# A change to a kernel

A Trainium2 kernel in Tile. Each change is traced through the code before it is run; then its result is given, and at the end why.

## The inputs

From the reference program:

~~~python
D_MODEL = 1024
BATCH = 1
SEQ = 512
DEPTH = 2
MIX_WIDTH = D_MODEL // 2
N_BRANCH = 3
NORM_EPS = 1e-6
SGU_GROUPS = 4
SGU_CHUNK = 128
SGU_WIDTH = MIX_WIDTH
SGU_GROUP_DIM = SGU_WIDTH // SGU_GROUPS
SWA_HEADS = 8
SWA_KV_HEADS = 2
SWA_HEAD_DIM = MIX_WIDTH // SWA_HEADS
SWA_GROUP = SWA_HEADS // SWA_KV_HEADS
WINDOW = 128
ROPE_THETA = 500000.0
ROPE_DIM = SWA_HEAD_DIM // 4
DN_HEADS = 4
DN_HEAD_DIM = MIX_WIDTH // DN_HEADS
DN_CONV = 4
DN_CHUNK = 64
D_FF = ((8 * D_MODEL // 3 + 255) // 256) * 256
IN_WIDTHS = (SGU_WIDTH, SGU_WIDTH,
             SWA_HEADS * SWA_HEAD_DIM, SWA_KV_HEADS * SWA_HEAD_DIM, SWA_KV_HEADS * SWA_HEAD_DIM,
             3 * MIX_WIDTH, MIX_WIDTH, DN_HEADS, DN_HEADS,
             N_BRANCH * D_MODEL)
IN_COLS = sum(IN_WIDTHS)
kernel_name = 'hybrid_gated_parallel_mixers'
_first_inputs = setup_inputs
~~~

The reference program's inputs, by name, type and shape:

~~~text
x: float32 [1, 512, 1024]
positions: int32 [1, 512]
attn_norm: float32 [2, 1024]
w_in: float32 [2, 1024, 6920]
sgu_ln_g: float32 [2, 512]
sgu_ln_b: float32 [2, 512]
sgu_w: float32 [2, 4, 128, 128]
sgu_b: float32 [2, 4, 128]
attn_sinks: float32 [2, 8]
dn_conv_w: float32 [2, 4, 1536]
dn_a_log: float32 [2, 4]
dn_dt_bias: float32 [2, 4]
dn_norm: float32 [2, 128]
w_branch: float32 [2, 3, 512, 1024]
w_out: float32 [2, 1024, 1024]
ffn_norm: float32 [2, 1024]
w_gate_up: float32 [2, 1024, 5632]
w_down: float32 [2, 2816, 1024]
final_norm: float32 [1024]
~~~

## The kernel

This version passes the check below.

~~~python
import math
from contextlib import ExitStack
import numpy as np
import concourse.bass as bass
import concourse.tile as tile
from concourse import mybir
from concourse._compat import with_exitstack
F32 = mybir.dt.float32
F32R = mybir.dt.float32r
I32 = mybir.dt.int32
AF = mybir.ActivationFunctionType
ALU = mybir.AluOpType
PE = mybir.EngineType.PE
AX = mybir.AxisListType
P = 128
T = 512
NCH = T // P
D = 1024
KT = D // P
DEPTH = 2
FF = 2816
KF = FF // P
EPS = 1e-6
HEAD_PERM = [0, 4, 1, 5, 2, 6, 3, 7]
LEVELS = [16, 32]
CI_QKV, CI_U, CI_Q, CI_V, CI_Z, CI_G = 0, 12, 16, 20, 24, 28
N_CI = 52
N_PAGES = 37
N_ROT = 8
N_PG2 = 12
def f32_bits(v, bits):
    m, e = math.frexp(v)
    return math.ldexp(round(m * (1 << bits)), e - bits)
@with_exitstack
def hybrid_kernel(ctx, tc, x0, pos, wi, wkv, wb, wo, wg, wd, gn, convw, lng, lnb, sguw, sgub,
                  sinks, alog, dtb, dnn, out, depth=DEPTH, dbg=None):
    nc = tc.nc
    PSUM = bass.MemoryType.PSUM
    dbg = dbg or {}
    const = ctx.enter_context(tc.tile_pool(name="const", bufs=1))
    lay = ctx.enter_context(tc.tile_pool(name="lay", bufs=1))
    base = ctx.enter_context(tc.tile_pool(name="base", bufs=1))
    wst = ctx.enter_context(tc.tile_pool(name="wst", bufs=3))
    psum = ctx.enter_context(tc.tile_pool(name="psum", bufs=4, space=PSUM))
    dram = ctx.enter_context(tc.tile_pool(name="dram", bufs=1, space=bass.MemoryType.DRAM))
    pages = ctx.enter_context(tc.tile_pool(name="pages", bufs=N_PAGES))
    uid = [0]
    def nm(s):
        uid[0] += 1
        return f"{s}_{uid[0]}"
    def pgf(shape, name):
        return pages.tile(shape, F32, tag="pg", name=nm(name))
    def rot(name):
        return base.tile([P, T], F32, tag="rot", name=nm(name), bufs=N_ROT)
    def pgr(name):
        return pages.tile([P, T], F32R, tag="pg", name=nm(name))
    def mm_bank():
        return psum.tile([P, 512], F32, tag="mm", name=nm("mm"))
    def mx_bank():
        return psum.tile([P, 512], F32, tag="mx", name=nm("mx"))
    def cst(shape, name, dt=F32):
        return const.tile(shape, dt, name=name, tag=name)
    ones = cst([P, P], "ones")
    nc.gpsimd.memset(ones, 1.0)
    def tri(name, pattern, base_, cm, cmp):
        t = cst([P, P], name)
        nc.gpsimd.affine_select(t, ones, pattern=pattern, compare_op=cmp, fill=0.0, base=base_,
                                channel_multiplier=cm)
        return t
    ident = tri("ident", [[1, P]], 0, -1, ALU.is_equal)
    tri_le = tri("tri_le", [[1, P]], 0, -1, ALU.is_ge)
    tri_gt = tri("tri_gt", [[-1, P]], 0, 1, ALU.is_gt)
    blk = {}
    for b in (16, 32, 64):
        t = cst([P, P], f"blk{b}")
        v = t.rearrange("p (n b) -> p n b", b=b)
        nc.gpsimd.affine_select(v, ones.rearrange("p (n b) -> p n b", b=b), pattern=[[-b, P // b], [0, b]],
                                compare_op=ALU.is_ge, fill=0.0, base=0, channel_multiplier=1)
        nc.gpsimd.affine_select(v, v, pattern=[[b, P // b], [0, b]],
                                compare_op=ALU.is_ge, fill=0.0, base=b - 1, channel_multiplier=-1)
        blk[b] = t
    lm = {}
    for b in LEVELS:
        t = cst([P, P], f"lm{b}")
        nc.gpsimd.tensor_tensor(t, blk[2 * b], blk[b], ALU.subtract)
        nc.gpsimd.tensor_tensor(t, t, tri_le, ALU.mult)
        lm[b] = t
    amask = cst([P, 2, P], "amask")
    zer = cst([P, P], "zer")
    nc.gpsimd.memset(zer, 0.0)
    nc.gpsimd.affine_select(amask[:, 0, :], zer, pattern=[[1, P]], compare_op=ALU.is_gt, fill=-1e30, base=0,
                            channel_multiplier=-1)
    nc.gpsimd.affine_select(amask[:, 1, :], zer, pattern=[[-1, P]], compare_op=ALU.is_ge, fill=-1e30, base=0,
                            channel_multiplier=1)
    half = cst([P, 16], "half")
    nc.vector.memset(half, 0.5)
    nhalf = cst([P, 16], "nhalf")
    nc.vector.memset(nhalf, -0.5)
    cosT = cst([P, NCH, 8], "cosT")
    sinT = cst([P, NCH, 8], "sinT")
    def rope_tables():
        with tc.tile_pool(name="rope", bufs=1) as rp:
            pi32 = rp.tile([P, NCH], I32, name="pi32")
            nc.sync.dma_start(pi32, pos)
            pf = rp.tile([P, NCH], F32, name="pf")
            nc.vector.tensor_copy(pf, pi32)
            inv = rp.tile([P, NCH, 8], F32, name="inv")
            for j in range(8):
                nc.vector.memset(inv[:, :, j:j + 1], float(np.float32(500000.0) ** np.float32(-(2 * j) / 16.0)))
            ang = rp.tile([P, NCH, 8], F32, name="ang")
            nc.vector.tensor_tensor(ang, inv, pf.unsqueeze(2).broadcast_to([P, NCH, 8]), ALU.mult)
            magic = 12582912.0
            n = rp.tile([P, NCH, 8], F32, name="n")
            nh = rp.tile([P, NCH, 8], F32, name="nh")
            nc.vector.tensor_scalar(n, ang, 1.0 / (2 * math.pi), magic, ALU.mult, ALU.add)
            nc.vector.tensor_scalar(n, n, magic, None, ALU.subtract)
            nc.vector.tensor_scalar(nh, n, 1.0 / 4096, magic, ALU.mult, ALU.add)
            nc.vector.tensor_scalar(nh, nh, magic, 4096.0, ALU.subtract, ALU.mult)
            nc.vector.tensor_tensor(n, n, nh, ALU.subtract)
            c1 = f32_bits(2 * math.pi, 12)
            c2 = f32_bits(2 * math.pi - c1, 12)
            c3 = 2 * math.pi - c1 - c2
            for c in (c1, c2, c3):
                for m in (nh, n):
                    nc.vector.scalar_tensor_tensor(ang, m, -c, ang, ALU.mult, ALU.add)
            lim = float(np.nextafter(np.float32(math.pi), np.float32(0)))
            nc.vector.tensor_scalar(ang, ang, lim, -lim, ALU.min, ALU.max)
            nc.scalar.activation(sinT, ang, AF.Sin)
            w = rp.tile([P, NCH, 8], F32, name="w")
            nc.vector.tensor_scalar(ang, ang, math.pi / 2, None, ALU.add)
            nc.vector.tensor_scalar(w, ang, math.pi, -2 * math.pi, ALU.is_gt, ALU.mult)
            nc.vector.tensor_tensor(ang, ang, w, ALU.add)
            nc.vector.tensor_scalar(ang, ang, lim, -lim, ALU.min, ALU.max)
            nc.scalar.activation(cosT, ang, AF.Sin)
    def wload(src, n=1024):
        st = wst.tile([P, 1024], F32, tag="st", name=nm("st"))
        hi = wst.tile([P, 1024], F32R, tag="wh", name=nm("wh"))
        lo = wst.tile([P, 1024], F32R, tag="wl", name=nm("wl"))
        nc.sync.dma_start(st[:, :n], src)
        nc.scalar.copy(hi[:, :n], st[:, :n])
        nc.vector.tensor_tensor(lo[:, :n], st[:, :n], hi[:, :n].bitcast(F32), ALU.subtract)
        return hi, lo
    def fm_acc(ps, w, off, xs, first, last):
        wh, wl = w
        for i, (xh, xl) in enumerate(xs):
            sl = slice(off + i * P, off + (i + 1) * P)
            nc.tensor.matmul(ps, lhsT=wh[:, sl], rhs=xh, start=first and i == 0, stop=False)
            nc.tensor.matmul(ps, lhsT=wh[:, sl], rhs=xl, start=False, stop=False)
            nc.tensor.matmul(ps, lhsT=wl[:, sl], rhs=xh, start=False, stop=last and i == len(xs) - 1)
    def fm_tile(src, xs):
        ps = mm_bank()
        fm_acc(ps, wload(src), 0, xs, True, True)
        return ps
    def tm_group(srcs, width, xs):
        banks = [mm_bank() for _ in range(NCH)]
        for j, src in enumerate(srcs):
            wh, wl = wload(src, 2 * width)
            for c in range(NCH):
                tk = slice(c * P, (c + 1) * P)
                for kk in range(2):
                    xh, xl = xs[2 * j + kk]
                    sl = slice(kk * width, (kk + 1) * width)
                    o = banks[c][:, :width]
                    nc.tensor.matmul(o, lhsT=xh[:, tk], rhs=wh[:, sl], start=j == 0 and kk == 0, stop=False)
                    nc.tensor.matmul(o, lhsT=xh[:, tk], rhs=wl[:, sl], start=False, stop=False)
                    nc.tensor.matmul(o, lhsT=xl[:, tk], rhs=wh[:, sl], start=False, stop=j == 3 and kk == 1)
        return banks
    gnt = cst([P, 2 * DEPTH + 1, KT], "gnt")
    nc.sync.dma_start(gnt, gn)
    def split_hl(k):
        return (base.tile([P, T], F32R, tag=f"hH{k}", name=nm("hH")),
                base.tile([P, T], F32R, tag=f"hL{k}", name=nm("hL")))
    class Norm:
        def __init__(self, gi, final=False):
            self.gi = gi
            self.final = final
            self.acc = rot("sqacc")
            self.xs = []
        def add(self, k, xt):
            g = gnt[:, self.gi, k:k + 1]
            if not self.final:
                xh, xl = split_hl(k)
                nc.scalar.activation(xh, xt, AF.Copy, scale=g)
                nc.vector.scalar_tensor_tensor(xl, xt, g, xh.bitcast(F32), ALU.mult, ALU.subtract)
                self.xs.append((xh, xl))
            if k == 0:
                nc.scalar.activation(self.acc, xt, AF.Square)
            else:
                sq = rot("sq")
                nc.scalar.activation(sq, xt, AF.Square)
                nc.gpsimd.tensor_tensor(self.acc, self.acc, sq, ALU.add)
        def finish(self):
            ps = mx_bank()
            for c in range(NCH):
                nc.tensor.matmul(ps[:, c:c + 1], lhsT=self.acc[:, c * P:(c + 1) * P], rhs=ones[:, 0:1],
                                 start=True, stop=True)
            ms = base.tile([P, NCH], F32, tag="ms", name=nm("ms"), bufs=2)
            nc.vector.tensor_scalar(ms, ps[:, :NCH], 1.0 / D, EPS, ALU.mult, ALU.add)
            self.rst = base.tile([P, NCH], F32, tag="rst", name=nm("rst"), bufs=2)
            nc.gpsimd.tensor_tensor(self.rst, ms, nhalf[:, :NCH], ALU.pow)
            dg = rot("dg")
            nc.vector.tensor_tensor(dg.rearrange("p (c t) -> p c t", c=NCH),
                                    ident.unsqueeze(1).broadcast_to([P, NCH, P]),
                                    self.rst.unsqueeze(2).broadcast_to([P, NCH, P]), ALU.mult)
            pr = mx_bank()
            nc.tensor.matmul(pr, lhsT=ones, rhs=dg, start=True, stop=True)
            self.rep = base.tile([P, T], F32, tag="rep", name=nm("rep"))
            nc.vector.tensor_copy(self.rep, pr)
    xscr = dram.tile([KT, P, T], F32, name="xscr")
    def dump(name, ap):
        if name in dbg:
            nc.sync.dma_start(dbg[name], ap)
    def layer(l, norm):
        xs = norm.xs
        rst, rep = norm.rst, norm.rep
        def lp(shape, name, src, pool=lay):
            t = pool.tile(shape, F32, tag=name, name=nm(name))
            nc.sync.dma_start(t, src)
            return t
        cw = lp([P, 12, 4], "cw", convw[l])
        snk = lp([P, 8], "snk", sinks[l])
        al = lp([P, 4], "al", alog[l])
        db = lp([P, 4], "db", dtb[l])
        dn = lp([P, P], "dn", dnn[l])
        wsT = lp([P, 4, P], "wsT", sguw[l])
        bsr = lp([P, 4, P], "bsr", sgub[l])
        nc.gpsimd.tensor_tensor(wsT, wsT, tri_le.unsqueeze(1).broadcast_to([P, 4, P]), ALU.mult)
        nsnk = lay.tile([P, 8], F32, tag="nsnk", name=nm("nsnk"))
        nc.vector.tensor_scalar(nsnk, snk, -1.0, None, ALU.mult)
        rst8 = lay.tile([P, NCH], F32, tag="rst8", name=nm("rst8"))
        nc.vector.tensor_scalar(rst8, rst, 0.125, None, ALU.mult)
        def br_tiles():
            return [pgr("brH") for i in range(4)], [pgr("brL") for i in range(4)]
        kraw = pgf([P, NCH, P], "kraw")
        ba = lay.tile([P, NCH, 8], F32, tag="ba", name=nm("ba"))
        banks = tm_group([wkv[l, j] for j in range(4)], 264, xs)
        vt = pgf([P, NCH, P], "vt")
        for c in range(NCH):
            r = rst[:, c:c + 1]
            nc.scalar.activation(kraw[:, c, :], banks[c][:, 0:128], AF.Copy, scale=r)
            nc.scalar.activation(vt[:, c, :], banks[c][:, 128:256], AF.Copy, scale=r)
            nc.vector.tensor_scalar(ba[:, c, :], banks[c][:, 256:264], r, None, ALU.mult)
        def small(name, n=16, bufs=1):
            return lay.tile([P, n], F32, tag=name, name=nm(name), bufs=bufs)
        def v44(t):
            return t.rearrange("p (c h) -> p c h", h=4)
        bet = small("bet")
        nc.vector.tensor_scalar(v44(bet), ba[:, :, 0:4], -1.0, 80.0, ALU.mult, ALU.min)
        nc.scalar.activation(bet, bet, AF.Exp)
        nc.vector.tensor_scalar(bet, bet, 1.0, None, ALU.add)
        nc.vector.reciprocal(bet, bet)
        sx = small("sx")
        nc.vector.tensor_tensor(v44(sx), ba[:, :, 4:8], db.unsqueeze(1).broadcast_to([P, NCH, 4]), ALU.add)
        se = small("se")
        nc.vector.scalar_tensor_tensor(se, sx, -1.0, sx, ALU.mult, ALU.min)
        nc.scalar.activation(se, se, AF.Exp)
        sz = small("sz")
        nc.vector.tensor_scalar(sz, se, 2.0, None, ALU.add)
        nc.vector.reciprocal(sz, sz)
        nc.vector.tensor_tensor(sz, sz, se, ALU.mult)
        sz2 = small("sz2")
        nc.vector.tensor_tensor(sz2, sz, sz, ALU.mult)
        spl = small("spl")
        nc.vector.tensor_scalar(spl, sz2, 1.0 / 17, None, ALU.mult)
        for kk in (15, 13, 11, 9, 7, 5, 3):
            nc.vector.scalar_tensor_tensor(spl, spl, 1.0 / kk, sz2, ALU.add, ALU.mult)
        nc.vector.scalar_tensor_tensor(spl, spl, 1.0, sz, ALU.add, ALU.mult)
        nc.vector.tensor_scalar(sx, sx, 0.0, None, ALU.max)
        nc.vector.scalar_tensor_tensor(spl, spl, 2.0, sx, ALU.mult, ALU.add)
        ea = small("ea", 4)
        nc.scalar.activation(ea, al, AF.Exp)
        nc.vector.tensor_scalar(ea, ea, -1.0, None, ALU.mult)
        gg = small("gg")
        nc.vector.tensor_tensor(v44(gg), v44(spl), ea.unsqueeze(1).broadcast_to([P, NCH, 4]), ALU.mult)
        pg = mx_bank()
        for i, lt in enumerate((tri_le, tri_gt, ones)):
            nc.tensor.matmul(pg[:, 16 * i:16 * i + 16], lhsT=lt, rhs=gg, start=True, stop=True)
        ex = small("ex", 48)
        nc.scalar.activation(ex, pg[:, :48], AF.Exp)
        egc, ekd, ecd = ex[:, 0:16], ex[:, 16:32], ex[:, 32:48]
        negc = small("negc")
        nc.vector.tensor_scalar(negc, egc, -1.0, None, ALU.mult)
        dump("gg", gg)
        dump("ex", ex)
        dump("bet", bet)
        zg = [pgf([P, T], "zg") for c in range(NCH)]
        def dn_proj(gi):
            qk, vv = [], []
            for hl in range(2):
                h = 2 * gi + hl
                t2 = [pgf([P, T], "dk"), pgf([P, T], "dq")]
                tv = pgf([P, T], "dv")
                for which, dst in ((1, t2[0]), (0, t2[1]), (2, tv)):
                    ti = which * 4 + h
                    ps = fm_tile(wi[l, CI_QKV + ti], xs)
                    pre = rot("pre")
                    nc.vector.tensor_tensor(pre, ps, rep, ALU.mult)
                    cv = rot("cv")
                    nc.vector.tensor_scalar(cv, pre, cw[:, ti, 3:4], None, ALU.mult)
                    for i in (2, 1, 0):
                        n = 3 - i
                        nc.vector.scalar_tensor_tensor(cv[:, n:], pre[:, :T - n], cw[:, ti, i:i + 1], cv[:, n:],
                                                       ALU.mult, ALU.add)
                    nc.scalar.activation(dst, cv, AF.Silu)
                qk.append(t2)
                vv.append(tv)
            return qk, vv
        def dn_group(gi, qk, vv, wk):
            hs = [2 * gi, 2 * gi + 1]
            def wt(shape, name, bufs=1):
                return wk.tile(shape, F32, tag=name, name=nm(name), bufs=bufs)
            def h2(t):
                return t[:, :256].rearrange("p (h i) -> p h i", h=2)
            def bc(m):
                return m.unsqueeze(1).broadcast_to([P, 2, P])
            def colb(t, i):
                return t[:, i:i + 2].unsqueeze(2).broadcast_to([P, 2, P])
            blkscr = dram.tile([8, 16 * 1032], F32, name=nm("blkscr"), tag=f"blkscr{gi}")
            las, kns, fqs = [], [], []
            for c in range(NCH):
                tk = slice(c * P, (c + 1) * P)
                col = [4 * c + h for h in hs]
                pt = mx_bank()
                pq = mx_bank()
                for hl in range(2):
                    nc.tensor.transpose(pt[:, hl * P:(hl + 1) * P], qk[hl][0][:, tk], ident)
                    nc.tensor.transpose(pt[:, 256 + hl * P:256 + (hl + 1) * P], vv[hl][:, tk], ident)
                    nc.tensor.transpose(pq[:, hl * P:(hl + 1) * P], qk[hl][1][:, tk], ident)
                ss = wt([P, 4], "ss", 4)
                jk = wt([P, P], "ojk", 2)
                for hl in range(2):
                    nc.scalar.activation(jk, pt[:, hl * P:(hl + 1) * P], AF.Square, accum_out=ss[:, hl:hl + 1])
                    nc.scalar.activation(jk, pq[:, hl * P:(hl + 1) * P], AF.Square, accum_out=ss[:, 2 + hl:3 + hl])
                nc.vector.tensor_scalar(ss, ss, EPS, None, ALU.add)
                nk = wt([P, 2], "nk", 2)
                nc.gpsimd.tensor_tensor(nk, ss[:, 0:2], half[:, :2], ALU.pow)
                sj = wt([P, 2], "sj", 2)
                nc.vector.reciprocal(sj, ss[:, 0:2])
                nc.vector.tensor_tensor(sj, sj, bet[:, col[0]:col[0] + 2], ALU.mult)
                kds = wt([P, 2], "kds", 2)
                nc.vector.tensor_tensor(kds, sj, ekd[:, col[0]:col[0] + 2], ALU.mult)
                fqs.append(ss)
                kn = pgf([P, 2, 2, P], "kn")
                nc.vector.tensor_tensor(kn[:, 0], pt[:, 0:256].rearrange("p (h d) -> p h d", h=2), colb(kds, 0), ALU.mult)
                nc.vector.tensor_tensor(kn[:, 1], pt[:, 256:512].rearrange("p (h d) -> p h d", h=2), colb(nk, 0), ALU.mult)
                kns.append(kn)
                lg = wt([P, 2, P], "lg", 1)
                pe_ = mx_bank()
                for hl in range(2):
                    nc.gpsimd.tensor_scalar(lg[:, hl, :], tri_gt, gg[:, col[hl]:col[hl] + 1], 1.0, ALU.mult, ALU.mult)
                    nc.tensor.matmul(pe_[:, hl * P:(hl + 1) * P], lhsT=lg[:, hl, :], rhs=tri_le, start=True, stop=True)
                dc = wt([P, 2, P], "dc", 2)
                nc.scalar.activation(dc, h2(pe_), AF.Exp)
                nc.gpsimd.tensor_tensor(dc, dc, bc(tri_le), ALU.mult)
                pgm = mx_bank()
                la = pgf([P, 2, 2, P], "la")
                for hl in range(2):
                    o = pgm[:, hl * 256:(hl + 1) * 256].rearrange("p (a i) -> p a i", a=2)
                    for a in range(2):
                        nc.tensor.matmul(o[:, a, :], lhsT=qk[hl][0][:, tk], rhs=qk[hl][a][:, tk],
                                         start=True, stop=True)
                    nc.vector.scalar_tensor_tensor(la[:, hl], o, sj[:, hl:hl + 1], bc(dc[:, hl, :]),
                                                   ALU.mult, ALU.mult)
                las.append(la)
                nc.gpsimd.dma_start(blkscr[2 * c:2 * c + 2, :P * P].rearrange("h (j i) -> j h i", i=P), la[:, :, 0, :])
            nx = wt([64, 16, 16], "nx")
            nc.gpsimd.dma_start(nx, blkscr.rearrange("m (n r) -> m n r", r=2064)[:, :, 0:2048]
                                .rearrange("m n (j x) -> (m n) j x", x=P)[:, :, 0:16])
            nc.vector.tensor_scalar(nx, nx, -1.0, None, ALU.mult)
            tb = wt([64, 16, 16], "tb")
            nc.gpsimd.memset(tb, 0.0)
            nc.gpsimd.memset(tb.rearrange("p a b -> p (a b)")[:, 0:256:17], 1.0)
            prd = wt([64, 240], "prd")
            for i in range(1, 16):
                v = prd[:, :i * i].rearrange("p (c k) -> p c k", k=i)
                nc.vector.tensor_tensor(v, tb[:, 0:i, 0:i].rearrange("p k c -> p c k"),
                                        nx[:, 0:i, i].unsqueeze(1).broadcast_to([64, i, i]), ALU.mult)
                nc.vector.tensor_reduce(tb[:, i, 0:i], v, axis=AX.X, op=ALU.add)
            ub = wt([64, 16, 16], "ub")
            nc.vector.tensor_copy(ub, tb.rearrange("p i c -> p c i"))
            tcol = []
            for t, n_ in ((tb, "t"), (ub, "u")):
                sc_ = dram.tile([64, 256], F32, name=nm("sc" + n_), tag=f"sc{n_}{gi}")
                nc.gpsimd.dma_start(sc_, t.rearrange("p a b -> p (a b)"))
                cc = wt([P, 8, 16], n_ + "c")
                nc.gpsimd.dma_start(cc, sc_.rearrange("(m n) (i c) -> (n i) m c", n=8, c=16))
                tcol.append(cc)
            S = None
            for c in range(NCH):
                tk = slice(c * P, (c + 1) * P)
                col = [4 * c + h for h in hs]
                la, kn = las[c], kns[c]
                def expand(cc, name):
                    t = wt([P, 2, P], name, 2)
                    for hl in range(2):
                        nc.gpsimd.tensor_tensor(t[:, hl].rearrange("p (n b) -> p n b", b=16),
                                                cc[:, 2 * c + hl, :].unsqueeze(1).broadcast_to([P, 8, 16]),
                                                blk[16].rearrange("p (n b) -> p n b", b=16), ALU.mult)
                    return t
                Tm = expand(tcol[0], "Tm")
                U = expand(tcol[1], "U")
                for b in (16, 32):
                    bm = wt([P, 2, P], "bm", 2)
                    nc.gpsimd.tensor_tensor(bm, la[:, :, 0, :], bc(lm[b]), ALU.mult)
                    py = mx_bank()
                    for hl in range(2):
                        nc.tensor.matmul(py[:, hl * P:(hl + 1) * P], lhsT=bm[:, hl, :], rhs=Tm[:, hl, :],
                                         start=True, stop=True)
                    ys = wt([P, 2, P], "ys", 2)
                    nc.scalar.copy(ys, h2(py))
                    pz = mx_bank()
                    if b == 16:
                        for hl in range(2):
                            nc.tensor.matmul(pz[:, hl * P:(hl + 1) * P], lhsT=U[:, hl, :], rhs=ys[:, hl, :],
                                             start=True, stop=True)
                        nc.vector.tensor_tensor(Tm, Tm, h2(pz), ALU.subtract)
                        U = wt([P, 2, P], "U", 2)
                        for hl in range(2):
                            nc.vector.transpose(U[:, hl, :], Tm[:, hl, :])
                    else:
                        for hl in range(2):
                            nc.tensor.matmul(pz[:, hl * P:(hl + 1) * P], lhsT=ys[:, hl, :], rhs=U[:, hl, :],
                                             start=True, stop=True)
                            nc.tensor.matmul(pz[0:64, 256 + hl * 64:256 + (hl + 1) * 64], lhsT=U[0:64, hl, 0:64],
                                             rhs=ys[0:64, hl, 0:64], start=True, stop=True)
                        nc.vector.tensor_tensor(Tm[0:64, :, 0:64], Tm[0:64, :, 0:64],
                                                pz[0:64, 256:384].rearrange("p (h i) -> p h i", h=2), ALU.subtract)
                        nc.vector.tensor_tensor(U, U, h2(pz), ALU.subtract)
                py = mx_bank()
                for hl in range(2):
                    nc.tensor.matmul(py[64:128, hl * 64:(hl + 1) * 64], lhsT=la[0:64, hl, 0, 64:128],
                                     rhs=Tm[0:64, hl, 0:64], start=True, stop=True)
                ys = wt([P, 2, P], "ys", 2)
                nc.scalar.copy(ys[64:128, :, 0:64], py[64:128, 0:128].rearrange("p (h i) -> p h i", h=2))
                pz = mx_bank()
                for hl in range(2):
                    nc.tensor.matmul(pz[0:64, hl * 64:(hl + 1) * 64], lhsT=ys[64:128, hl, 0:64],
                                     rhs=U[64:128, hl, 64:128], start=True, stop=True)
                nc.vector.tensor_scalar(U[0:64, :, 64:128], pz[0:64, 0:128].rearrange("p (h i) -> p h i", h=2),
                                        -1.0, None, ALU.mult)
                if c == 0 and gi == 0:
                    dump("U", U)
                    dump("la", la)
                if c > 0:
                    pk = mx_bank()
                    x_ = wt([P, 2, P], "x")
                    for hl in range(2):
                        nc.tensor.matmul(pk[:, hl * P:(hl + 1) * P], lhsT=qk[hl][0][:, tk], rhs=S[:, hl, :],
                                         start=True, stop=True)
                    for hl in range(2):
                        nc.vector.scalar_tensor_tensor(x_[:, hl, :], pk[:, hl * P:(hl + 1) * P],
                                                       negc[:, col[hl]:col[hl] + 1], kn[:, 1, hl, :],
                                                       ALU.mult, ALU.add)
                else:
                    x_ = kn[:, 1]
                pY = mx_bank()
                for hl in range(2):
                    nc.tensor.matmul(pY[:, hl * P:(hl + 1) * P], lhsT=U[:, hl, :], rhs=x_[:, hl, :],
                                     start=True, stop=True)
                y = wt([P, 2, P], "y", 1)
                nc.scalar.copy(y, h2(pY))
                Sp = S
                if c < NCH - 1:
                    pS = mx_bank()
                    for hl in range(2):
                        nc.tensor.matmul(pS[:, hl * P:(hl + 1) * P], lhsT=kn[:, 0, hl, :], rhs=y[:, hl, :],
                                         start=True, stop=True)
                    Sn = wt([P, 2, P], "S", 2)
                    if c == 0:
                        nc.vector.tensor_copy(Sn, h2(pS))
                    else:
                        for hl in range(2):
                            nc.vector.scalar_tensor_tensor(Sn[:, hl, :], S[:, hl, :], ecd[:, col[hl]:col[hl] + 1],
                                                           pS[:, hl * P:(hl + 1) * P], ALU.mult, ALU.add)
                    S = Sn
                o_ = wt([P, 2, P], "o", 2)
                if c > 0:
                    pq = mx_bank()
                    for hl in range(2):
                        nc.tensor.matmul(pq[:, hl * P:(hl + 1) * P], lhsT=qk[hl][1][:, tk], rhs=Sp[:, hl, :],
                                         start=True, stop=True)
                    nc.vector.tensor_tensor(o_, h2(pq), colb(egc, col[0]), ALU.mult)
                pa = mx_bank()
                for hl in range(2):
                    nc.tensor.matmul(pa[:, hl * P:(hl + 1) * P], lhsT=la[:, hl, 1, :], rhs=y[:, hl, :],
                                     start=True, stop=True)
                if c > 0:
                    nc.vector.tensor_tensor(o_, h2(pa), o_, ALU.add)
                else:
                    nc.scalar.copy(o_, h2(pa))
                ms = wt([P, 2], "oms", 2)
                jk = wt([P, P], "ojk", 2)
                for hl in range(2):
                    nc.scalar.activation(jk, o_[:, hl, :], AF.Square, accum_out=ms[:, hl:hl + 1])
                f = wt([P, 2], "of", 2)
                nc.vector.tensor_scalar(ms, ms, 1.0 / P, None, ALU.mult)
                nc.vector.scalar_tensor_tensor(f, fqs[c][:, 2:4], P * EPS, ms, ALU.mult, ALU.add)
                nc.gpsimd.tensor_tensor(f, f, nhalf[:, :2], ALU.pow)
                for hl in range(2):
                    zh = zg[c][:, hs[hl] * P:(hs[hl] + 1) * P]
                    nc.vector.scalar_tensor_tensor(zh, o_[:, hl, :], f[:, hl:hl + 1], zh, ALU.mult, ALU.mult)
        def sgu(aH, aL):
            lg_ = pgf([P, T], "lng")
            lb_ = pgf([P, T], "lnb")
            nc.sync.dma_start(lg_, lng[l])
            nc.sync.dma_start(lb_, lnb[l])
            banks = tm_group([wi[l, CI_V + j] for j in range(4)], 512, xs)
            vns = []
            for c in range(NCH):
                gv = pgf([P, T], "gv")
                nc.scalar.activation(gv, banks[c], AF.Gelu_apprx_tanh, scale=rst[:, c:c + 1])
                vns.append(gv)
            us = []
            for m in range(4):
                ps = fm_tile(wi[l, CI_U + m], xs)
                u = pgf([P, T], "u")
                nc.vector.tensor_tensor(u, ps, rep, ALU.mult)
                nc.scalar.activation(u, u, AF.Gelu_apprx_tanh)
                us.append(u)
            for c in range(NCH):
                gv = vns[c]
                st6 = lay.tile([P, 6], F32, tag="st6", name=nm("st6"), bufs=2)
                nc.vector.bn_stats(st6, gv)
                mv = lay.tile([P, 2], F32, tag="mv", name=nm("mv"), bufs=2)
                nc.vector.bn_aggr(mv, st6)
                rs = lay.tile([P, 1], F32, tag="rs", name=nm("rs"), bufs=2)
                nc.vector.tensor_scalar(rs, mv[:, 1:2], EPS, None, ALU.add)
                nc.gpsimd.tensor_tensor(rs, rs, nhalf[:, 0:1], ALU.pow)
                nc.vector.tensor_scalar(gv, gv, mv[:, 0:1], rs, ALU.subtract, ALU.mult)
                nc.gpsimd.tensor_tensor(gv, gv, lg_, ALU.mult)
                nc.gpsimd.tensor_tensor(gv, gv, lb_, ALU.add)
                pm = mx_bank()
                for g in range(4):
                    nc.tensor.matmul(pm[:, g * P:(g + 1) * P], lhsT=gv[:, g * P:(g + 1) * P], rhs=wsT[:, g, :],
                                     start=True, stop=True)
                mx = rot("mxd").rearrange("p (g t) -> p g t", g=4)
                nc.vector.tensor_tensor(mx, pm.rearrange("p (g t) -> p g t", g=4), bsr, ALU.add)
                tk = slice(c * P, (c + 1) * P)
                for g in range(4):
                    nc.gpsimd.tensor_tensor(mx[:, g, :], mx[:, g, :], us[g][:, tk], ALU.mult)
                    nc.scalar.copy(aH[g][:, tk], mx[:, g, :])
                    nc.vector.tensor_tensor(aL[g][:, tk], mx[:, g, :], aH[g][:, tk].bitcast(F32), ALU.subtract)
        def attention(get_br):
            banks = tm_group([wi[l, CI_Q + j] for j in range(4)], 512, xs)
            qks = []
            for c in range(NCH):
                qk = pgf([P, 8, 64], "aq")
                nc.scalar.activation(qk.rearrange("p h d -> p (h d)"), banks[c], AF.Copy,
                                     scale=rst8[:, c:c + 1])
                qks.append(qk)
            kT = pgf([P, NCH, P], "kT")
            bH = bL = None
            def rope(t, c, nh):
                x4 = t[:, :, 0:16].rearrange("p h (a d) -> p h a d", a=2)
                ra = lay.tile([P, 8, 2, 8], F32, tag="ra", name=nm("ra"))[:, :nh]
                rb = lay.tile([P, 8, 2, 8], F32, tag="rb", name=nm("rb"))[:, :nh]
                for a in range(2):
                    nc.gpsimd.tensor_tensor(ra[:, :, a, :], x4[:, :, a, :],
                                            cosT[:, c, :].unsqueeze(1).broadcast_to([P, nh, 8]), ALU.mult)
                    nc.gpsimd.tensor_tensor(rb[:, :, a, :], x4[:, :, a, :],
                                            sinT[:, c, :].unsqueeze(1).broadcast_to([P, nh, 8]), ALU.mult)
                nc.gpsimd.tensor_tensor(x4[:, :, 0, :], ra[:, :, 0, :], rb[:, :, 1, :], ALU.subtract)
                nc.gpsimd.tensor_tensor(x4[:, :, 1, :], ra[:, :, 1, :], rb[:, :, 0, :], ALU.add)
            for c in range(NCH):
                qk = qks[c]
                rope(qk, c, 8)
                rope(kraw[:, c, :].rearrange("p (h d) -> p h d", h=2), c, 2)
                pq = mx_bank()
                pk = mx_bank()
                for j in range(4):
                    nc.tensor.transpose(pq[:, j * P:(j + 1) * P],
                                        qk[:, 2 * j:2 * j + 2, :].rearrange("p h d -> p (h d)"), ident)
                nc.tensor.transpose(pk[:, :P], kraw[:, c, :], ident)
                qT = pgf([P, 4, P], "qT")
                nc.scalar.copy(qT, pq.rearrange("p (j t) -> p j t", j=4))
                nc.scalar.copy(kT[:, c, :], pk[:, :P])
                c0 = max(c - 1, 0)
                nb = c - c0 + 1
                w = nb * P
                den = lay.tile([P, 8], F32, tag="den", name=nm("den"), bufs=2)
                PT = []
                for j in range(4):
                    pl = mx_bank()
                    mxv = lay.tile([P, 2], F32, tag="mxv", name=nm("mxv"), bufs=2)
                    pr = pgf([P, 2, 256], "pr")
                    for a in range(2):
                        rows = slice(a * 64, (a + 1) * 64)
                        o = pl[:, a * 256:a * 256 + w]
                        nc.tensor.matmul(o.rearrange("p (b t) -> p b t", t=P), lhsT=qT[rows, j, :],
                                         rhs=kT[rows, c0:c + 1, :], start=True, stop=True)
                        nc.vector.tensor_tensor_reduce(pr[:, a, :w], o,
                                                       amask[:, 2 - nb:, :].rearrange("p b t -> p (b t)"),
                                                       1.0, -3e38, ALU.add, ALU.max, accum_out=mxv[:, a:a + 1])
                    ng = lay.tile([P, 2], F32, tag="ng", name=nm("ng"), bufs=2)
                    nc.vector.scalar_tensor_tensor(ng, mxv, -1.0, nsnk[:, 2 * j:2 * j + 2], ALU.mult, ALU.min)
                    es = lay.tile([P, 2], F32, tag="es", name=nm("es"), bufs=2)
                    rsum = lay.tile([P, 2], F32, tag="rsum", name=nm("rsum"), bufs=2)
                    nc.vector.tensor_tensor(es, ng, nsnk[:, 2 * j:2 * j + 2], ALU.subtract)
                    nc.scalar.activation(es, es, AF.Exp)
                    for a in range(2):
                        nc.scalar.activation(pr[:, a, :w], pr[:, a, :w], AF.Exp, bias=ng[:, a:a + 1],
                                             accum_out=rsum[:, a:a + 1])
                    nc.vector.tensor_tensor(den[:, 2 * j:2 * j + 2], rsum, es, ALU.add)
                    pp = mx_bank()
                    for a in range(2):
                        for bb in range(nb):
                            i = a * nb + bb
                            nc.tensor.transpose(pp[:, i * P:(i + 1) * P], pr[:, a, bb * P:(bb + 1) * P], ident)
                    pT = pgf([P, 4, P], "pT")
                    nc.scalar.copy(pT[:, :2 * nb, :], pp[:, :2 * w].rearrange("p (i t) -> p i t", t=P))
                    PT.append(pT)
                nc.vector.reciprocal(den, den)
                po = mx_bank()
                with tc.manual_schedule(engines={PE}):
                    for j in range(4):
                        for a in range(2):
                            i = 2 * j + a
                            for bb in range(nb):
                                nc.tensor.matmul(po[:, i * 64:(i + 1) * 64], lhsT=PT[j][:, a * nb + bb, :],
                                                 rhs=vt[:, c0 + bb, a * 64:(a + 1) * 64],
                                                 start=bb == 0, stop=bb == nb - 1)
                ob = pgf([P, 8, 64], "ob")
                nc.vector.tensor_tensor(ob, po.rearrange("p (h d) -> p h d", h=8),
                                        den.unsqueeze(2).broadcast_to([P, 8, 64]), ALU.mult)
                if bH is None:
                    bH, bL = get_br()
                to_branch([ob.rearrange("p h d -> p (h d)")[:, i * P:(i + 1) * P] for i in range(4)], bH, bL, c)
        def to_branch(srcs, bH, bL, c):
            tk = slice(c * P, (c + 1) * P)
            pt = mx_bank()
            for i, s in enumerate(srcs):
                nc.tensor.transpose(pt[:, i * P:(i + 1) * P], s, ident)
            for i in range(len(srcs)):
                nc.scalar.copy(bH[i][:, tk], pt[:, i * P:(i + 1) * P])
                nc.vector.tensor_tensor(bL[i][:, tk], pt[:, i * P:(i + 1) * P], bH[i][:, tk].bitcast(F32),
                                        ALU.subtract)
        merged = [None] * KT
        def branch(bi, bH, bL):
            bx = list(zip(bH, bL))
            w = None
            for m in range(KT):
                pgt = fm_tile(wi[l, CI_G + bi * KT + m], xs)
                gt = rot("gt")
                nc.vector.tensor_tensor(gt, pgt, rep, ALU.mult)
                nc.scalar.activation(gt, gt, AF.Sigmoid)
                if m % 2 == 0:
                    w = wload(wb[l, bi, m // 2])
                pb = mm_bank()
                fm_acc(pb, w, (m % 2) * 512, bx, True, True)
                if bi == 0:
                    mg = pgf([P, T], "mg")
                    nc.vector.tensor_tensor(mg, pb, gt, ALU.mult)
                    merged[m] = mg
                else:
                    nc.vector.tensor_tensor(gt, pb, gt, ALU.mult)
                    nc.gpsimd.tensor_tensor(merged[m], merged[m], gt, ALU.add)
        f0 = dn_proj(0)
        banks = tm_group([wi[l, CI_Z + j] for j in range(4)], 512, xs)
        for c in range(NCH):
            z = zg[c]
            nc.scalar.activation(z, banks[c], AF.Silu, scale=rst[:, c:c + 1])
            zv = z.rearrange("p (h e) -> p h e", h=4)
            nc.gpsimd.tensor_tensor(zv, zv, dn.unsqueeze(1).broadcast_to([P, 4, P]), ALU.mult)
        with tc.tile_pool(name=f"dw{l}", bufs=1, reuse_waits="tile") as dw:
            dn_group(0, *f0, dw)
            aH, aL = br_tiles()
            sgu(aH, aL)
            for i in range(4):
                dump(f"outa{i}", aH[i].bitcast(F32))
            box = []
            def get_b():
                box.append(br_tiles())
                return box[0]
            f1 = dn_proj(1)
            dn_group(1, *f1, dw)
            branch(0, aH, aL)
            attention(get_b)
            bH, bL = box[0]
            for i in range(4):
                dump(f"outb{i}", bH[i].bitcast(F32))
            branch(1, bH, bL)
            cH, cL = br_tiles()
            for gi in range(2):
                for c in range(NCH):
                    to_branch([zg[c][:, (2 * gi + i) * P:(2 * gi + i + 1) * P] for i in range(2)], cH[2 * gi:2 * gi + 2],
                              cL[2 * gi:2 * gi + 2], c)
            for i in range(4):
                dump(f"outc{i}", cH[i].bitcast(F32))
            branch(2, cH, cL)
        ms_ = []
        for k in range(KT):
            mh = pgr("mH")
            ml_ = pgr("mL")
            nc.scalar.copy(mh, merged[k])
            nc.vector.tensor_tensor(ml_, merged[k], mh.bitcast(F32), ALU.subtract)
            ms_.append((mh, ml_))
        nx = Norm(2 * l + 1)
        xold = x0 if l == 0 else xscr
        for m in range(KT):
            ps = fm_tile(wo[l, m], ms_)
            xt = rot("xt")
            nc.sync.dma_start(xt, xold[m])
            nc.vector.tensor_tensor(xt, ps, xt, ALU.add)
            nc.sync.dma_start(xscr[m], xt)
            nx.add(m, xt)
        nx.finish()
        last = l == depth - 1
        with tc.tile_pool(name=f"ffn{l}", bufs=1, reuse_waits="tile") as fp:
            hx, rep2 = nx.xs, nx.rep
            act = []
            def act_page(i):
                if i < N_PG2 // 2:
                    return fp.tile([P, T], F32R, tag="pg2", name=nm("act"), bufs=N_PG2)
                return pgr("act")
            for i in range(KF):
                pgt = fm_tile(wg[l, 2 * i], hx)
                pup = fm_tile(wg[l, 2 * i + 1], hx)
                s = rot("s")
                nc.vector.tensor_tensor(s, pgt, rep2, ALU.mult)
                nc.scalar.activation(s, s, AF.Silu)
                nc.gpsimd.tensor_tensor(s, s, rep2, ALU.mult)
                nc.vector.tensor_tensor(s, pup, s, ALU.mult)
                ah = act_page(i)
                al_ = act_page(i)
                nc.scalar.copy(ah, s)
                nc.gpsimd.tensor_tensor(al_, s, ah.bitcast(F32), ALU.subtract)
                act.append((ah, al_))
            nn = Norm(2 * DEPTH if last else 2 * l + 2, final=last)
            xf = []
            for m in range(KT):
                pd = mm_bank()
                for j, (k0, k1) in enumerate(((0, 8), (8, 16), (16, 22))):
                    w = wload(wd[l, m, :, k0 * P:k1 * P], (k1 - k0) * P)
                    fm_acc(pd, w, 0, act[k0:k1], j == 0, j == 2)
                if last:
                    xt = pgf([P, T], "xf")
                else:
                    xt = rot("xt")
                nc.sync.dma_start(xt, xscr[m])
                nc.vector.tensor_tensor(xt, pd, xt, ALU.add)
                if not last:
                    nc.sync.dma_start(xscr[m], xt)
                nn.add(m, xt)
                xf.append(xt)
            nn.finish()
            if last:
                for m in range(KT):
                    nc.vector.scalar_tensor_tensor(xf[m], xf[m], gnt[:, nn.gi, m:m + 1], nn.rep,
                                                   ALU.mult, ALU.mult)
                    nc.sync.dma_start(out[m], xf[m])
        return nn
    norm = Norm(0)
    for k in range(KT):
        xt = rot("xt")
        nc.sync.dma_start(xt, x0[k])
        norm.add(k, xt)
    norm.finish()
    rope_tables()
    for l in range(depth):
        norm = layer(l, norm)
def _tiles_fm(w):
    K, C = w.shape
    return w.reshape(K // P, P, C // P, P).transpose(2, 1, 0, 3).reshape(C // P, P, K)
def _tiles_tm(w):
    K, C = w.shape
    return w.reshape(K // (2 * P), 2, P, C).transpose(0, 2, 1, 3).reshape(K // (2 * P), P, 2 * C)
def _rep(a):
    return np.ascontiguousarray(np.broadcast_to(a[..., None, :], a.shape[:-1] + (P,) + a.shape[-1:]))
def _layout(x, positions, attn_norm, w_in, sgu_ln_g, sgu_ln_b, sgu_w, sgu_b, attn_sinks, dn_conv_w, dn_a_log,
            dn_dt_bias, dn_norm, w_branch, w_out, ffn_norm, w_gate_up, w_down, final_norm):
    L = w_in.shape[0]
    cuts = np.cumsum([0, 512, 512, 512, 128, 128, 1536, 512, 4, 4, 3072])
    perm = np.concatenate([np.arange(h * 64, (h + 1) * 64) for h in HEAD_PERM])
    wi, wkv, wb, wg, wd, wo = [], [], [], [], [], []
    for l in range(L):
        u, v, q, k, vb, qkv, z, be, a, gt = [w_in[l][:, cuts[i]:cuts[i + 1]] for i in range(10)]
        wi.append(np.concatenate([_tiles_fm(qkv), _tiles_fm(u), _tiles_tm(q[:, perm]), _tiles_tm(v), _tiles_tm(z),
                                  _tiles_fm(gt)]))
        wkv.append(_tiles_tm(np.concatenate([k, vb, be, a], axis=1)))
        br = []
        for i in range(3):
            w = w_branch[l, i][perm] if i == 1 else w_branch[l, i]
            t = _tiles_fm(w)
            br.append(t.reshape(4, 2, P, 512).transpose(0, 2, 1, 3).reshape(4, P, 1024))
        wb.append(np.stack(br))
        wo.append(_tiles_fm(w_out[l]))
        g = _tiles_fm(w_gate_up[l])
        wg.append(np.stack([g[:KF], g[KF:]], axis=1).reshape(2 * KF, P, 1024))
        wd.append(_tiles_fm(w_down[l]))
    gn = np.concatenate([np.stack([attn_norm, ffn_norm], axis=1).reshape(2 * L, D), final_norm[None]])
    return {
        "x0": x[0].T.reshape(KT, P, T),
        "pos": positions[0].reshape(NCH, P).T,
        "wi": np.stack(wi), "wkv": np.stack(wkv), "wb": np.stack(wb), "wo": np.stack(wo), "wg": np.stack(wg),
        "wd": np.stack(wd),
        "gn": gn.reshape(2 * L + 1, KT, P).transpose(2, 0, 1),
        "convw": dn_conv_w.reshape(L, 4, 12, P).transpose(0, 3, 2, 1),
        "lng": _rep(sgu_ln_g), "lnb": _rep(sgu_ln_b),
        "sguw": sgu_w.transpose(0, 3, 1, 2),
        "sgub": _rep(sgu_b.reshape(L, 512)).reshape(L, P, 4, P),
        "sinks": _rep(attn_sinks[:, HEAD_PERM]),
        "alog": _rep(dn_a_log), "dtb": _rep(dn_dt_bias), "dnn": _rep(dn_norm),
    }
_ORDER = ["x0", "pos", "wi", "wkv", "wb", "wo", "wg", "wd", "gn", "convw", "lng", "lnb", "sguw", "sgub", "sinks",
          "alog", "dtb", "dnn"]
def kernel(**inputs):
    import concourse.bacc as bacc
    from concourse.bass_utils import run_bass_kernel_spmd
    lay = _layout(**{k: np.asarray(v) for k, v in inputs.items()})
    nc = bacc.Bacc("TRN2", target_bir_lowering=False, num_devices=1)
    arrays, args = {}, []
    for name in _ORDER:
        a = np.ascontiguousarray(lay[name])
        arrays[f"in_{name}"] = a
        args.append(nc.dram_tensor(f"in_{name}", a.shape, mybir.dt.from_np(a.dtype), kind="ExternalInput").ap())
    out = nc.dram_tensor("out", (KT, P, T), F32, kind="ExternalOutput").ap()
    with tile.TileContext(nc) as tc:
        hybrid_kernel(tc, *args, out)
    r = run_bass_kernel_spmd(nc, [arrays], core_ids=[0])
    o = r.results[0]["out"]
    return np.ascontiguousarray(o.reshape(D, T).T)[None]
~~~

## The check

Each version is built for the chip and then run in the instruction-level simulator with its race detector on. The run must end, and the outputs must be finite and agree with the reference within bounds. A version can fail by a data race, a semaphore race, a deadlock, NaN or inf, wrong values, a read of memory that it has not written, or a refusal by the build. The simulator fills memory that was never written with NaN and refuses most reads of bytes that still belong to an earlier tile. Tile gives a tile its slot at its first write; tiles of one tag take their slots in the order in which the code first writes them, while other ready work may be reordered; a deadlock over slots is found when the kernel is built.

## Change 1, to the kernel above

~~~diff
--- before.py
+++ after.py
@@ -28,6 +28,8 @@
 N_PAGES = 37
 N_ROT = 8
 N_PG2 = 12
+ORDER = ["d0", "z", "sgu", "d1", "att", "A", "B", "C"]
+ORDER_FIRST = "A"
 def f32_bits(v, bits):
     m, e = math.frexp(v)
     return math.ldexp(round(m * (1 << bits)), e - bits)
@@ -635,58 +637,60 @@
                 nc.vector.tensor_tensor(bL[i][:, tk], pt[:, i * P:(i + 1) * P], bH[i][:, tk].bitcast(F32),
                                         ALU.subtract)
         merged = [None] * KT
-        def branch(bi, bH, bL):
+        def branch(bi, bH, bL, first):
             bx = list(zip(bH, bL))
             w = None
             for m in range(KT):
                 pgt = fm_tile(wi[l, CI_G + bi * KT + m], xs)
-                gt = rot("gt")
+                gt = pgf([P, T], "gt")
                 nc.vector.tensor_tensor(gt, pgt, rep, ALU.mult)
                 nc.scalar.activation(gt, gt, AF.Sigmoid)
                 if m % 2 == 0:
                     w = wload(wb[l, bi, m // 2])
                 pb = mm_bank()
                 fm_acc(pb, w, (m % 2) * 512, bx, True, True)
-                if bi == 0:
+                if first:
                     mg = pgf([P, T], "mg")
                     nc.vector.tensor_tensor(mg, pb, gt, ALU.mult)
                     merged[m] = mg
                 else:
                     nc.vector.tensor_tensor(gt, pb, gt, ALU.mult)
                     nc.gpsimd.tensor_tensor(merged[m], merged[m], gt, ALU.add)
-        f0 = dn_proj(0)
-        banks = tm_group([wi[l, CI_Z + j] for j in range(4)], 512, xs)
-        for c in range(NCH):
-            z = zg[c]
-            nc.scalar.activation(z, banks[c], AF.Silu, scale=rst[:, c:c + 1])
-            zv = z.rearrange("p (h e) -> p h e", h=4)
-            nc.gpsimd.tensor_tensor(zv, zv, dn.unsqueeze(1).broadcast_to([P, 4, P]), ALU.mult)
+        def z_proj():
+            banks = tm_group([wi[l, CI_Z + j] for j in range(4)], 512, xs)
+            for c in range(NCH):
+                z = zg[c]
+                nc.scalar.activation(z, banks[c], AF.Silu, scale=rst[:, c:c + 1])
+                zv = z.rearrange("p (h e) -> p h e", h=4)
+                nc.gpsimd.tensor_tensor(zv, zv, dn.unsqueeze(1).broadcast_to([P, 4, P]), ALU.mult)
+        box = {}
+        def get(key):
+            if key not in box:
+                box[key] = br_tiles()
+            return box[key]
         with tc.tile_pool(name=f"dw{l}", bufs=1, reuse_waits="tile") as dw:
-            dn_group(0, *f0, dw)
-            aH, aL = br_tiles()
-            sgu(aH, aL)
-            for i in range(4):
-                dump(f"outa{i}", aH[i].bitcast(F32))
-            box = []
-            def get_b():
-                box.append(br_tiles())
-                return box[0]
-            f1 = dn_proj(1)
-            dn_group(1, *f1, dw)
-            branch(0, aH, aL)
-            attention(get_b)
-            bH, bL = box[0]
-            for i in range(4):
-                dump(f"outb{i}", bH[i].bitcast(F32))
-            branch(1, bH, bL)
-            cH, cL = br_tiles()
-            for gi in range(2):
-                for c in range(NCH):
-                    to_branch([zg[c][:, (2 * gi + i) * P:(2 * gi + i + 1) * P] for i in range(2)], cH[2 * gi:2 * gi + 2],
-                              cL[2 * gi:2 * gi + 2], c)
-            for i in range(4):
-                dump(f"outc{i}", cH[i].bitcast(F32))
-            branch(2, cH, cL)
+            for step in ORDER:
+                if step in ("d0", "d1"):
+                    gi = int(step[1])
+                    dn_group(gi, *dn_proj(gi), dw)
+                elif step == "z":
+                    z_proj()
+                elif step == "sgu":
+                    sgu(*get("a"))
+                elif step == "att":
+                    attention(lambda: get("b"))
+                elif step in ("A", "B"):
+                    branch("AB".index(step), *get(step.lower()), first=step == ORDER_FIRST)
+                elif step == "C":
+                    cH, cL = get("c")
+                    for gi in range(2):
+                        for c in range(NCH):
+                            to_branch([zg[c][:, (2 * gi + i) * P:(2 * gi + i + 1) * P] for i in range(2)],
+                                      cH[2 * gi:2 * gi + 2], cL[2 * gi:2 * gi + 2], c)
+                    branch(2, cH, cL, first=False)
+            for key in "abc":
+                for i in range(4):
+                    dump(f"out{key}{i}", box[key][0][i].bitcast(F32))
         ms_ = []
         for k in range(KT):
             mh = pgr("mH")
~~~

### Trace

**Step 1. The hunks in order.**
- Constants: adds `ORDER = ["d0", "z", "sgu", "d1", "att", "A", "B", "C"]` and `ORDER_FIRST = "A"`.
- `branch`: gains `first`; `gt` moves from tag `rot` (8 slots, pool `base`) to tag `pg` (37 slots, pool `pages`); `if bi == 0` becomes `if first`.
- The z projection becomes `z_proj()`, which writes `zg[0..3]` from four `mm` banks.
- `get(key)` creates the branch tiles lazily, 8 pages a key.
- The body becomes a loop over `ORDER`. `dn_proj(0)` now runs inside the `dw` pool, `z_proj` is a separate step, and `branch(0)` follows attention. The dumps move to the end.

**Step 2. The `first` argument and `merged`.**
Can `merged[m]` be read before it is created? The calls to `branch` come in the order A, B, C. `first=step == ORDER_FIRST` is True for A, False for B, and C passes `first=False`. A writes `mg` for m = 0..7 and sets `merged[m]`; B and C then add to it. `"AB".index(step)` gives bi = 0 and 1, so the weight indices `CI_G + bi * KT + m` and `wb[l, bi, m // 2]` are as before. This is sound.

**Step 3. The lazy tiles.**
`sgu(*get("a"))` creates key a; A reads key a. `attention(lambda: get("b"))` calls `get_br()` once, at c = 0, because `bH is None` only then; B finds key b. C creates key c. At the end `box["a"]`, `box["b"]` and `box["c"]` all exist, and `dump` does nothing since `dbg` is empty. No name is missing.

**Step 4. The page count, tag `pg`, 37 slots.**
Does the new order or the moved `gt` run out of slots at build time? Pages live in code order:
- Start: kraw and vt, 2.
- d0: `dn_proj(0)` adds 2 × 3 = 6, so 8; `kn` and `la` for four chunks add 8, so 16. `zg` then adds 4, so at most 20. Afterwards kraw, vt and zg remain, 6.
- z: no new tile.
- sgu: lng, lnb 2, gv 4, u 4, a 8: 6 + 18 = 24. Afterwards 14.
- d1: 14 + 6 + 8 = 28. Afterwards 14.
- att: aq 4 and kT 1 give 19; with qT, pr, four pT, ob and the 8 of b, at most 19 + 15 = 34. Afterwards zg 4, a 8, b 8 = 20.
- A: mg 8 and one or two gt, 30. Afterwards a is free.
- B: zg 4, b 8, mg 8, gt 2 = 22. C: zg 4, c 8, mg 8, gt 2 = 22.
- Merge: mg 8 with 16 mH and mL pages, 24.

All of these stay below 37. The FFN pages are untouched. There is no slot cycle here.

**Step 5. `gt` as a page.**
`gt` is written whole by `nc.vector.tensor_tensor(gt, pgt, rep, ALU.mult)`, then updated by ScalarE, then by VectorE, and read by GpSimd in SBUF. The shape [P, T] in F32 is the same as a `rot` tile, and only `pgt` and `pb` are in PSUM, one per VectorE instruction. The operands are legal: no GpSimd instruction reads PSUM, and each VectorE instruction has one PSUM input, as the Trainium skill's PSUM page requires.

**Step 6. The step "d0" before "z": who writes `zg`?**
`zg = [pgf([P, T], "zg") for c in range(NCH)]` only names four tiles; it writes nothing. Before the change, the `activation(z, banks[c], AF.Silu, ...)` loop stood between `f0 = dn_proj(0)` and `dn_group(0, *f0, dw)`. Now the first trip of the loop has step = "d0", gi = 0, and executes `dn_group(gi, *dn_proj(gi), dw)` whole. The second trip has step = "z" and writes `zg`.

Does `dn_group` read `zg`? Its last lines are:
`zh = zg[c][:, hs[hl] * P:(hs[hl] + 1) * P]`
`nc.vector.scalar_tensor_tensor(zh, o_[:, hl, :], f[:, hl:hl + 1], zh, ALU.mult, ALU.mult)`
The fourth operand `zh` is a tensor input. For gi = 0, c = 0, hl = 0, `hs[0]` = 0, so columns 0..127 of `zg[0]` are read and written by one instruction. No earlier instruction in the layer writes these columns. The same holds for hl = 1 (columns 128..255) and for c = 1, 2 and 3.

Could the scheduler move `z_proj` ahead? Dependences follow the order in which the code records accesses. `z_proj` writes the same columns after `dn_group` has read and written them, so it is held behind by WAR and WAW. Reordering cannot rescue the read.

**Step 7. What those bytes hold.**
The slot for `zg[0]` is given at its first write, which is this same instruction. In layer 0 the tiles written earlier under `pg` are kraw, vt, six of `dn_proj`, and the `kn` and `la` pages, at most 16 of 37. If the slot is a fresh one, the bytes were never written and the simulator has NaN in them. If it is a reused one, the bytes belong to an earlier tile and the read is refused. Either way the input of `scalar_tensor_tensor` is not the z gate. The printed lines do not show which slot is picked, but the fault is a read before any write in both cases.

**Step 8. What would follow.**
Suppose the read went through. `z_proj` then does `activation(z, banks[c], AF.Silu, ...)` over all 512 columns of `zg[c]`, which erases the group 0 products in columns 0..255. The step "d1" has `hs = [2, 3]` and multiplies columns 256..511 correctly. Step C would transpose columns 0..255 holding only the normed gate without the delta-net output, so half of branch C would be wrong. NaN in the first read would be overwritten, and would not reach the output through `zg`. So wrong values stand behind the bad read as a second fault.

**Step 9. The remaining places.**
`dn_proj(1)` reads only `xs`, `rep`, `cw` and the weights, all written earlier. In the first trip `dn_proj(0)` is evaluated as an argument before `dn_group` is entered, so its tiles are written first. A follows attention; `aH` and `aL` stay live, counted in step 4. `z_proj` takes four `mm` banks and frees each by its activation, so no PSUM wait is circular.

**Step 10. Weighing.**
The slot total stays under its limit, the operands are legal, and the engines' waits are derived from recorded accesses, so a build refusal or deadlock is not expected. The certain fault on every schedule is the read of `zg[0][:, 0:128]` in `dn_group(0)` before `z_proj` writes it. It comes ahead of the wrong values of step 8. NaN arising from that read is possible as a label, but its cause is the unwritten memory. The forecast is a failure by a read of memory that was never written or still holds another tile's data.

Verdict before the run: it reads memory that it has not written, or goes out of bounds (chance of passing: 2 in 100).

### Result

The version read memory that it had not written, or went out of bounds.

~~~text
RuntimeError: Attempt to read data for sbuf tensor zg_78_441 (id: 99) accessed memory that's uninitialized
~~~

## Trying a fix

Step 6 found this fault: the message names a `zg` tile, `zg_78_441`, uninitialized as `dn_group` for "d0" reads it through `zh`. The repair must write `zg` before that read. Swapping two entries of `ORDER` does so and keeps the configurable loop.

~~~diff
--- before.py
+++ after.py
@@ -29,5 +29,5 @@
 N_ROT = 8
 N_PG2 = 12
-ORDER = ["d0", "z", "sgu", "d1", "att", "A", "B", "C"]
+ORDER = ["z", "d0", "sgu", "d1", "att", "A", "B", "C"]
 ORDER_FIRST = "A"
 def f32_bits(v, bits):
~~~

With "z" first, `z_proj` writes all 512 columns of each `zg` tile before either delta-net group multiplies into it, and nothing erases those products later. Pages reach 2 + 4 + 6 + 8 = 20 in "d0" and at most 34 of 37 in attention. The four `mm` banks of `z_proj` follow those of the key and value projection, whose readers do not need `zg`. A slot cycle around the moved `gt` is the small remaining risk. Chance of passing: 93 in 100.

The patched version passed the check.

The run confirms that with "z" first every read of `zg` finds written bytes, and that no slot cycle or second fault stops the build; the patched version was not run on a chip. The patch cures the fault. It gives up only the place of `dn_proj(0)` ahead of the z projection. Another place to mend is the "d0" step, whose projection could again run before "z" and its `dn_group` after it.

## Why change 1 failed

The rule that decides the case, that a VectorE instruction's read of a tile needs an earlier write recorded in code order, follows from the code and the message; `pgf` writes nothing, and an in-place update does not count as a write before its own read.

In the passing kernel the z loop stood between `dn_proj(0)` and `dn_group(0, ...)`, so the columns that `zh` names were written before `dn_group` read them.

A chip's output would be wrong (not run): by the code, `z_proj` then overwrites columns 0 to 255 of `zg`, discarding group 0's output from branch C.

The trace in hindsight. Step 6 decided it and holds. The recount of pages agrees with step 4: 2 + 6 + 8 = 16 before `zg`, 20 with it, 28 in d1, 34 in attention, 30 in A, all under 37. Step 7 left the slot open, since the printed lines do not show it; the message settles that the bytes were uninitialized rather than another tile's. Step 8's second fault, the gate overwriting group 0's product, was not reached, and the patched version does not have it, because "z" comes before "d0".

To carry over. When straight-line kernel code is turned into a list of reorderable steps, check for each read inside a step, in-place updates included, that an earlier instruction in the new order has written those bytes, since creating the tile writes nothing.
